# A change to a kernel

A Trainium2 kernel in raw Bass. Each change is traced through the code before it is run; then its result is given, and at the end why.

## The inputs

From the reference program:

~~~python
D_MODEL = 2048
BATCH = 1
SEQ = 512
DEPTH = 1
DEC_BATCH = 1
DEC_SEQ = 256
PAST_LEN = 128
ATTN_HEADS = 16
ATTN_HEAD_DIM = 128
ATTN_WIDTH = ATTN_HEADS * ATTN_HEAD_DIM
DILATED_PATTERNS = ((128, 1), (512, 4), (2048, 16))
N_BUCKETS = 32
BUCKET_MAX_DIST = 1024
SSM_HEADS = 32
SSM_HEAD_DIM = 64
SSM_WIDTH = SSM_HEADS * SSM_HEAD_DIM
SSM_GROUPS = 4
SSM_HEADS_PER_GROUP = SSM_HEADS // SSM_GROUPS
SSM_STATE = 128
CONV_WIDTH = 5
CHUNK = 128
CONV_CH = SSM_WIDTH + 2 * SSM_GROUPS * SSM_STATE
MIX_WIDTH = ATTN_WIDTH + SSM_WIDTH
IN_COLS = 4 * ATTN_WIDTH + SSM_WIDTH + CONV_CH + 2 * SSM_HEADS
EPS = 1e-6
kernel_name = "hybrid_dilated_attn_ssd_encoder"
_drawn_inputs = setup_inputs
def setup_inputs(seed: int = 0) -> dict:
    key = jax.random.key(seed)
    ks = jax.random.split(key, 16)
    f32 = jnp.float32
    dt0 = jnp.exp(jax.random.uniform(ks[8], (DEPTH, SSM_HEADS), f32) * (math.log(0.1) - math.log(0.001))
                  + math.log(0.001))
    dt1 = jnp.exp(jax.random.uniform(ks[9], (DEPTH, SSM_HEADS), f32) * (math.log(0.1) - math.log(0.001))
                  + math.log(0.001))
    return {
        "x_prompt": jax.random.normal(ks[0], (BATCH, SEQ, D_MODEL), f32),
        "x_sample": jax.random.normal(ks[1], (DEC_BATCH, DEC_SEQ, D_MODEL), f32),
        "pre_norm_g": 1.0 + 0.1 * jax.random.normal(ks[2], (DEPTH, D_MODEL), f32),
        "w_in": jax.random.normal(ks[3], (DEPTH, D_MODEL, IN_COLS), f32) * D_MODEL ** -0.5,
        "rel_bias_table": 0.5 * jax.random.normal(ks[4], (N_BUCKETS, ATTN_HEADS), f32),
        "attn_norm_g": 1.0 + 0.1 * jax.random.normal(ks[5], (DEPTH, ATTN_WIDTH), f32),
        "conv_w": jax.random.normal(ks[6], (DEPTH, CONV_WIDTH, CONV_CH), f32) * CONV_WIDTH ** -0.5,
        "conv_b": 0.02 * jax.random.normal(ks[7], (DEPTH, CONV_CH), f32),
        "dt_bias_fwd": dt0 + jnp.log(-jnp.expm1(-dt0)),
        "dt_bias_bwd": dt1 + jnp.log(-jnp.expm1(-dt1)),
        "a_log_fwd": jnp.log(jax.random.uniform(ks[10], (DEPTH, SSM_HEADS), f32, 1.0, 16.0)),
        "a_log_bwd": jnp.log(jax.random.uniform(ks[11], (DEPTH, SSM_HEADS), f32, 1.0, 16.0)),
        "d_skip": 1.0 + 0.1 * jax.random.normal(ks[12], (DEPTH, SSM_HEADS), f32),
        "ssm_norm_g": 1.0 + 0.1 * jax.random.normal(ks[13], (DEPTH, SSM_WIDTH), f32),
        "w_out": jax.random.normal(ks[14], (DEPTH, MIX_WIDTH, D_MODEL), f32) * MIX_WIDTH ** -0.5,
        "post_norm_g": 1.0 + 0.1 * jax.random.normal(ks[15], (DEPTH, D_MODEL), f32),
    }
def setup_inputs(seed=0):
    import zlib
    import numpy as np
    out = dict(_drawn_inputs(seed))
    spreads = {}
    factors = {'conv_b': 2.956}
    for name, (base, spread) in spreads.items():
        noise = np.random.default_rng([zlib.crc32(name.encode()), seed]).standard_normal(out[name].shape)
        drawn = base * np.exp(spread * noise) if base else spread * noise
        out[name] = __import__('jax').numpy.asarray(drawn.astype(out[name].dtype))
    for name, factor in factors.items():
        out[name] = (out[name] * factor).astype(out[name].dtype)
    return out
~~~

## The kernel

This version passes the check below. Parts that the changes do not touch are left out, as marked.

~~~python
import math
from contextlib import ExitStack
import numpy as np
import concourse.bass as bass
from concourse import mybir
P = 128
D_MODEL = 2048
SEQ, DEC_SEQ = 512, 256
T = SEQ + DEC_SEQ
HEADS, HEAD_DIM = 16, 128
WINDOWS = ((128, 1), (512, 4), (2048, 16))
N_BUCKETS, BUCKET_MAX_DIST = 32, 1024
SSM_HEADS, SSM_GROUPS = 32, 4
Q_SCALE = HEAD_DIM ** -0.5
# ... lines 15 to 17 left out
KT = D_MODEL // P
TT = T // P
PCH = SEQ // P
HALF_T = T // 2
KC = 4
NCH = KT // KC
# ... lines 24 to 37 stand in the diff
NC = CONV_TILES * NCH
HK = KT // 2
# ... lines 40 to 44 left out
STRIP = SEQ + 3 * P
BROW = 1024
# ... lines 47 to 54 left out
PAIRS = sum(r[3] for r in RUNS)
GRP = 4
STEPS = 32 // GRP
STEP_GROUPS = (4, 5, 6, 7, 0, 1, 2, 3)
# ... lines 59 to 76 left out
    count = sum(((rel % dil == 0) & (np.abs(rel) <= win // 2)).astype(np.int64) for win, dil in WINDOWS)
# ... lines 78 to 81 left out
def encoder(nc, x_prompt, x_sample, pre_g, w_in, rel_table, attn_g, conv_w, conv_b, dtb_f, dtb_b,
# ... lines 83 to 86 left out
    ds = bass.ds
    ctx = ExitStack()
    with ctx:
# ... lines 90 to 96 left out
        def sem(name):
            return ctx.enter_context(nc.semaphore(name))
# ... lines 99 to 106 left out
        q_hi, q_lo, k_hi, k_lo = (sb(n, [P, T], f32r) for n in ("q_hi", "q_lo", "k_hi", "k_lo"))
# ... lines 108 to 121 left out
        coef_cur, loc_cur, dt_cur = cur[:, 8:36], cur[:, 36:60], cur[:, 60:84]
# ... lines 123 to 135 left out
        at = [0]
# ... lines 137 to 140 left out
        XW = T + 8
        xs_raw = carve(XW)
        vT, v_tok, za, xsT, zs = (carve(T) for _ in range(5))
        strip = carve(STRIP)
# ... lines 145 to 149 left out
        decay = carve(4 * T)
        er = carve(2 * T)
        cb = carve(PAIRS * P + 2 * T)
# ... lines 153 to 157 left out
        oT = stage[:, probs_at + 2 * T:probs_at + 3 * T]
# ... lines 159 to 203 left out
        small_in, hot_in, brow_out = sem("small_in"), sem("hot_in"), sem("brow_out")
        strip_out = sem("strip_out")
# ... lines 206 to 217 left out
            "wsum_done", "half_done", "snap_done", "comb_done", "c21_done"))
# ... lines 219 to 225 stand in the diff
        bc_conved, bc_silu, pcb_ready, pcb_read, cb_stored = (sem(n) for n in (
# ... lines 227 to 232 left out
        strip_in, decay_in, er_in, cb_in = sem("strip_in"), sem("decay_in"), sem("er_in"), sem("cb_in")
        scores_ready, sscores_ready, pt_ready, pts_ready, pv_ready, vt_ready = (sem(n) for n in (
# ... lines 235 to 237 left out
        o_out, o_sq, att_gated, ua_stored, vt_out = (sem(n) for n in (
            "o_out", "o_sq", "att_gated", "ua_stored", "vt_out"))
        conved, xs_silu, xt_ready, xt_out, xsc_done, decay_arg, decay_exp, wmat_done = (sem(n) for n in (
            "conved", "xs_silu", "xt_ready", "xt_out", "xsc_done", "decay_arg", "decay_exp", "wmat_done"))
        off_ready, off_read, diag_ready, y_gated, ys_stored = (sem(n) for n in (
            "off_ready", "off_read", "diag_ready", "y_gated", "ys_stored"))
# ... lines 244 to 255 left out
        w_rows = w_in[0].rearrange("(k p) n -> p k n", p=P)
        w2_rows = w_out[0].rearrange("(k p) n -> p k n", p=P)
        win_chunk = lambda m: PRO_CHUNKS + m
        half_of = lambda p, n: NC + HP * p + n
        chunk_of = lambda i, m: NC + HTOT + IT_CHUNKS * i + m
        tile_of = lambda i, j: CONV_TILES + TILES * i + j
        parity_of = lambda ip, j: (1 + TILES * ip + j) % 2
# ... lines 263 to 269 left out
        def _(sp):
# ... lines 271 to 283 left out
            def load_w(n, col, c, width=P, waited=False):
                src = w_rows[:, c * KC:(c + 1) * KC, ds(col, width)]
                if not waited and (not isinstance(n, int) or n >= NCH):
                    sp.wait_ge(w_lo_done, n - NCH + 1)
                sp.dma_start(w_raw[:, c, :].rearrange("p (k n) -> p k n", k=KC)[:, :, 0:width], src
                             ).then_inc(w_in_s[c], 16)
# ... lines 290 to 299 left out
            sp.dma_start(brow_scr, brow).then_inc(brow_out, 16)
# ... lines 301 to 309 left out
            with sp.Fori(1, SSM_GROUPS) as g:
                gcol = sp.snap(g * P)
                for j, base in enumerate((COL_B, COL_C)):
                    for c in range(NCH):
# ... lines 314 to 324 stand in the diff
            def store_c1(p):
                dst = zx_scr[ds(p * (2 * P) + WIN * P, P), :]
# ... lines 327 to 431 left out
        def _(pe):
# ... lines 433 to 556 left out
            QK_PASSES = ((q_hi, k_hi), (q_hi, k_lo), (q_lo, k_hi))
            def slot(s, a, i):
# ... lines 559 to 564 stand in the diff
                                                    start=(n == 0), stop=(n == 2))
                        last.then_inc(scores_ready, 1)
                if a is not None and s == 1:
                    pe.wait_ge(biased, 6 * a + 1)
                    for t in range(2):
                        for n, (q, k) in enumerate(QK_PASSES):
                            last = nc.tensor.matmul(ps[:, 4, t * DEC_SEQ:(t + 1) * DEC_SEQ],
# ... lines 572 to 578 stand in the diff
                        for t in range(PCH):
# ... lines 580 to 586 stand in the diff
                        for t in range(2):
                            o = b * DEC_SEQ
                            last = nc.tensor.transpose(
# ... lines 590 to 596 stand in the diff
                        last = nc.tensor.matmul(ps[:, 5, :], v_tok[:, b * P:(b + 1) * P],
# ... lines 598 to 600 left out
                    for b in range(2):
                        last = nc.tensor.matmul(ps[:, 6, 0:DEC_SEQ], v_tok[:, SEQ + b * P:SEQ + (b + 1) * P],
# ... lines 603 to 609 stand in the diff
                            c = 3 * half + q
# ... lines 611 to 620 stand in the diff
                                continue
                            b, o = (bp, lc) if lc < PCH else (bs, lc - PCH)
                            for q in range(n):
                                pr = pair0 + q
                                last = nc.tensor.matmul(ps[:, b, o * P:(o + 1) * P], xsc[:, pr * P:(pr + 1) * P],
# ... lines 626 to 632 stand in the diff
                        b, o = (5, c) if c < PCH else (6, c - PCH)
                        for h in range(2):
                            last = nc.tensor.matmul(
                                ps[64 * h:64 * h + 64, b, o * P:(o + 1) * P],
                                x_tok[:, c * P + 64 * h:c * P + 64 * h + 64],
# ... lines 638 to 650 stand in the diff
                                                       vT[:, c * P:(c + 1) * P], ident)
                        last.then_inc(vt_ready, 1)
            for s in range(2 * WIN):
                j, half = divmod(s, 2)
# ... lines 655 to 681 left out
            def pair(p, pp):
                first = isinstance(p, int) and p == 0
                if not (isinstance(p, int) and p < 2):
                    pe.wait_ge(c21_done, p - 1)
                block_product(p, pp, 0, 0, y11, True)
                if first:
                    pe.wait_ge(t_lo_done, 1)
                    pe.wait_ge(tile_out, CONV_TILES)
                block_product(p, pp, 1, 2, t1, True)
                pe.wait_ge(snap_done, 3 * p + 1)
                if first:
                    pe.wait_ge(t_lo_done, 3)
                block_product(p, pp, 2, 0, t2, False)
                block_product(p, pp, 3, 1, y21, True)
                pe.wait_ge(snap_done, 3 * p + 3)
                block_product(p, pp, 4, 0, t3, False)
                block_product(p, pp, 5, 2, y22, False)
                pe.wait_ge(comb_done, 3 * p + 2)
                if first:
                    pe.wait_ge(t_lo_done, 4)
                block_product(p, pp, 6, 0, t4, False)
# ... lines 703 to 707 left out
            def iteration(i, ip, a):
                for s in range(IT_CHUNKS):
                    j, c = divmod(s, NCH)
                    if a is None and s == 0:
                        pe.wait_ge(comb_done, 3 * NP)
                        pe.wait_ge(y12_back, 2)
                    if a is None and s == NCH:
                        pe.wait_ge(c21_done, NP)
# ... lines 716 to 725 stand in the diff
                        last = nc.tensor.matmul(
                            ps[:, bank, :], m[par][:, k * T + t * P:k * T + (t + 1) * P],
# ... lines 728 to 741 left out
            def out_pair(pair):
                for par in range(2):
# ... lines 744 to 753 left out
                    for nb in range(NB):
                        unit = pair * (2 * NB) + (par * NB + nb)
                        if not (isinstance(unit, int) and unit == 0):
# ... lines 757 to 771 stand in the diff
            part(0, 0, 5, 5)
            out_pair(0)
            with pe.Fori(1, STEPS // 2 - 1) as pair:
                out_pair(pair)
            out_pair(STEPS // 2 - 1)
        @block.scalar
        def _(act):
# ... lines 779 to 793 left out
            def tile_ready(tile):
                act.wait_ge(tile_done, tile + 1)
            def tile_into(tile, parity, dst, func=ACT.Copy, scale=1.0):
                nc.scalar.activation(dst.rearrange("p (b t) -> p b t", b=2),
                                     ps[:, 2 * parity:2 * parity + 2, 0:HALF_T], func, scale=scale
                                     ).then_inc(tile_out, 1)
            def tile_hi(parity, dst, scale):
                nc.scalar.activation(dst[:, :].rearrange("p (b t) -> p b t", b=2),
                                     ps[:, 2 * parity:2 * parity + 2, 0:HALF_T], ACT.Copy, scale=scale
                                     ).then_inc(qk_hi_done, 1)
# ... lines 804 to 864 left out
            def rows_and_coefs():
# ... lines 866 to 872 left out
                act.dma_start(er_scr, er_rows).then_inc(rows_stored, 16)
                act.wait_ge(cum_ready, 3)
                nc.scalar.activation(coef[:, :], ps[:, 7, 0:PAIRS * 32], ACT.Exp).then_inc(coef_exp, 1)
            for s in range(2):
                for m in (2 * s + 4, 2 * s + 5):
                    split_hi(m, m % NCH, m // NCH)
                if s == 1:
# ... lines 880 to 885 left out
                    nc.scalar.activation(cur[0:1, 120:121], cur[0:1, 114:115], ACT.Copy).then_inc(tile_out, 1)
            act.wait_ge(h_lo_done, 2 * KT)
# ... lines 888 to 893 stand in the diff
# ... lines 894 to 897 left out
            def silu_of_gates(a):
                for dst, came in ((za, za_in), (zs, zs_in)):
# ... lines 900 to 931 stand in the diff
                    for t in range(PCH):
                        nc.scalar.activation(probs[:, t * SEQ:(t + 1) * SEQ], probs[:, t * SEQ:(t + 1) * SEQ], ACT.Exp,
                                             bias=nmx[:, t:t + 1], accum_out=lsum[:, t:t + 1]).then_inc(probs_exp, 1)
                if a is not None and s == 1:
# ... lines 936 to 938 left out
                    for t in range(2):
                        nc.scalar.activation(probs_s[:, t * DEC_SEQ:(t + 1) * DEC_SEQ],
# ... lines 941 to 965 stand in the diff
                    nc.scalar.activation(oT[:, SEQ:T], ps[:, 6, 0:DEC_SEQ], ACT.Copy).then_inc(o_out, 1)
# ... lines 967 to 1003 stand in the diff
            for s in range(2 * WIN):
                for m in (2 * s + 4, 2 * s + 5):
                    if m < WIN * NCH:
# ... lines 1007 to 1011 left out
                if s % 2:
# ... lines 1013 to 1017 left out
                    act.wait_ge(tile_out, PRO_TILES + w + 1)
                    act.dma_start(zx_scr[w * P:(w + 1) * P, :], win_buf[w % 2]).then_inc(win_out[w % 2], 16)
# ... lines 1020 to 1046 left out
            def pair(p, pp):
                first = isinstance(p, int) and p == 0
                for n in range(HP):
                    half_hi(p, pp, n)
                    if n == 2 and not first:
                        c21_of(p - 1, 1 - pp)
                    if n == 4:
                        if not first:
                            act.wait_ge(c1_out, 16 * p)
                        snapshot(p, pp, 0, 2, c1_buf[:, 0:HALF_T])
                    if n == 6:
                        if not first:
                            act.wait_ge(c2_out, 16 * p)
                        else:
                            act.wait_ge(win_out[1], 16 * (WIN // 2))
                        snapshot(p, pp, 2, 4, c2_buf[:, HALF_T:T])
                    if n == 8:
# ... lines 1064 to 1077 stand in the diff
                act.wait_ge(w_in_s[m], 16 * CONV_TILES + 16)
# ... lines 1079 to 1088 left out
            def iteration(i, ip, a, final=False):
                for s in range(IT_CHUNKS):
                    m = s + NCH
# ... lines 1092 to 1098 stand in the diff
                iteration(i, i % 2, i - 1, final=(i == HEADS - 1))
# ... lines 1100 to 1107 left out
            def m_split_first(k):
                act.wait_ge(u_first_in[k], 16)
                kt = STEP_GROUPS[0] * GRP + k
                nc.scalar.activation(m_hi[0][:, k * T:(k + 1) * T], u_first[k], ACT.Copy,
                                     scale=mix_cols[:, kt:kt + 1]).then_inc(m_hi_done, 1)
# ... lines 1113 to 1116 left out
            act.wait_ge(tile_done, CONV_TILES + TILES * HEADS)
            w2_split(0)
            for s in range(IT_CHUNKS):
# ... lines 1120 to 1129 stand in the diff
                    act.wait_ge(u_in, 16 * s)
# ... lines 1131 to 1133 left out
                nc.scalar.activation(m_hi[s % 2][:, k * T:(k + 1) * T], u_raw[:, k * T:(k + 1) * T], ACT.Copy,
                                     scale=mix_cols[:, kt:kt + 1]).then_inc(m_hi_done, 1)
# ... lines 1136 to 1160 left out
        def _(dve):
# ... lines 1162 to 1165 left out
            def settle():
                dve.wait_ge(dve_seq, seq[0] + seq[1])
# ... lines 1168 to 1211 left out
            def convolve(dst, src, tap, bias, done):
                W = T + 4
# ... lines 1214 to 1250 left out
            def tt(out, a, b, op):
                did(nc.vector.tensor_tensor(out, a, b, op))
# ... lines 1253 to 1332 left out
            def columns_of_heads(a):
                did(copy(coef_cur.rearrange("p (r h) -> p r h", h=2),
                         coef[:, :].rearrange("p (r h) -> p r h", h=32)[:, :, ds(a * 2, 2)]))
                for dst, src in ((loc_cur, loc_cols), (dt_cur, dt_cols)):
                    for d in range(2):
                        did(copy(dst[:, 12 * d:12 * d + 12].rearrange("p (h c) -> p c h", h=2),
                                 src[:, :].rearrange("p (c n) -> p c n", c=TT)[:, :, ds(a * 2 + 32 * d, 2)]))
# ... lines 1340 to 1358 stand in the diff
                    tt(part, part, own.unsqueeze(1).broadcast_to([P, 2, T]), ALU.mult)
                settle()
                nc.vector.tensor_tensor(decay[:, 0:2 * T], decay[:, 0:2 * T], decay[:, 2 * T:4 * T], ALU.add
                                        ).then_inc(wmat_done, 1)
            def tile_lo(n, parity, lo, hi, scale):
                dve.wait_ge(qk_hi_done, n + 1)
                nc.vector.scalar_tensor_tensor(
                    lo[:, :].rearrange("p (b t) -> p b t", b=2), ps[:, 2 * parity:2 * parity + 2, 0:HALF_T], scale,
# ... lines 1367 to 1375 stand in the diff
                if s == 0 and i is None:
                    dve.wait_ge(scores_ready, PCH * a + PCH)
                    dve.wait_ge(strip_in, 16 * a + 16)
                if s == 0 and i is not None:
                    columns_of_channels(a)
                    dve.wait_ge(scores_ready, PCH * a + PCH)
# ... lines 1382 to 1387 stand in the diff
                            out=probs[:, t * SEQ:(t + 1) * SEQ], in0=ps[:, 4 + t, :], in1=strip[:, o:o + SEQ],
                            scale=1.0, scalar=-3e38, op0=ALU.add, op1=ALU.max,
# ... lines 1390 to 1397 stand in the diff
                    did(nc.vector.reciprocal(rinv[:, 0:4], lsum[:, 0:4]))
                    for t in range(2):
                        o = SEQ - P - t * P
                        nc.vector.tensor_tensor_reduce(
                            out=probs_s[:, t * DEC_SEQ:(t + 1) * DEC_SEQ],
                            in0=ps[:, 4, t * DEC_SEQ:(t + 1) * DEC_SEQ], in1=strip[:, o:o + DEC_SEQ],
                            scale=1.0, scalar=-3e38, op0=ALU.add, op1=ALU.max,
# ... lines 1405 to 1411 left out
                if s == 2:
                    dve.wait_ge(probs_exp, 6 * a + 6)
                    did(nc.vector.reciprocal(rinv[:, 4:6], lsum[:, 4:6]))
                    settle()
                    for t in range(2):
# ... lines 1417 to 1437 stand in the diff
                        ins = nc.vector.tensor_tensor(
                            xsc[:, pair0 * P:(pair0 + n) * P].rearrange("p (r n) -> p r n", n=64),
                            x_tok[:, sc0 * P:(sc0 + n) * P].rearrange("p (r n) -> p r n", n=64),
# ... lines 1441 to 1451 stand in the diff
                    for d, bp, bs, p0, p1, q0 in ((0, 5, 6, P, SEQ, P), (1, 7, 4, 0, SEQ - P, 0)):
                        dve.wait_ge(off_ready, 2 * a + d + 1)
                        tt(ytmp[:, p0:p1], ps[:, bp, p0:p1], er[:, d * T + p0:d * T + p1], ALU.mult)
                        nc.vector.tensor_tensor(ytmp[:, SEQ + q0:SEQ + q0 + P], ps[:, bs, q0:q0 + P],
                                                er[:, d * T + SEQ + q0:d * T + SEQ + q0 + P], ALU.mult
                                                ).then_inc(off_read, 1)
                        settle()
                        tt(y[:, p0:p1], y[:, p0:p1], ytmp[:, p0:p1], ALU.add)
                        dve.wait_ge(off_read, 2 * a + d + 1)
# ... lines 1461 to 1467 stand in the diff
                    tt(y[:, SEQ:T], y[:, SEQ:T], ps[:, 6, 0:DEC_SEQ], ALU.add)
# ... lines 1469 to 1477 stand in the diff
            def t_lo_of(n, dst, src, hi):
                dve.wait_ge(t_hi_done, n)
                nc.vector.tensor_tensor(dst, src, hi.bitcast(f32), ALU.subtract).then_inc(t_lo_done, 1)
            def t_part(t, r):
                return t[r][:, :].rearrange("p (k t) -> p k t", t=HALF_T)
            def t_step(s):
                if s == 1:
# ... lines 1485 to 1488 left out
                    nc.vector.tensor_tensor(t_block(0), t_block(2), t_block(0), ALU.subtract).then_inc(t_sum, 1)
                if s == 4:
                    block_sum(t_block(1), 1, 1)
                    settle()
                    nc.vector.tensor_tensor(t_block(2), t_block(1), t_block(2), ALU.subtract).then_inc(t_sum, 1)
# ... lines 1494 to 1576 left out
            nc.vector.memset(xs_raw[:, 6 + T:8 + T], 0.0).then_inc(pads, 1)
            dve.wait_ge(c2_out, 16 * NP)
            did(nc.vector.memset(osq_sum[:, :], 0.0))
            def iteration(i, ip, a, final=False):
                for s in range(IT_CHUNKS):
                    m = s + NCH
# ... lines 1583 to 1589 stand in the diff
                        settle()
                        convolve_xs(i)
# ... lines 1592 to 1594 left out
            def w2_split(u):
                dve.wait_ge(w2_hi_done, u + 1)
                nc.vector.tensor_tensor(w2_lo[w2_slot(u)], w2_raw[u % 2] if u >= 2 else w2_first,
                                        w2_hi[w2_slot(u)].bitcast(f32),
                                        ALU.subtract).then_inc(w2_lo_done, 1)
            def m_split_first(k):
                dve.wait_ge(m_hi_done, k + 1)
                kt = STEP_GROUPS[0] * GRP + k
                nc.vector.scalar_tensor_tensor(
                    m_lo[0][:, k * T:(k + 1) * T], u_first[k], mix_cols[:, kt:kt + 1],
                    m_hi[0][:, k * T:(k + 1) * T].bitcast(f32), ALU.mult, ALU.subtract).then_inc(m_lo_done, 1)
                if k == 0:
                    nc.vector.tensor_tensor(ssum, u_first[0], u_first[0], ALU.mult).then_inc(usq_added, 1)
                else:
                    dve.wait_ge(usq_done, k)
                    dve.wait_ge(usq_added, k)
                    ins = nc.vector.tensor_tensor(ssum, ssum, usq_first, ALU.add)
                    ins.then_inc(ssum_ready if k == GRP - 1 else usq_added, 1)
            for s in range(IT_CHUNKS):
                step(s, HEADS - 1, None)
                if s == 1:
# ... lines 1616 to 1628 stand in the diff
            dve.wait_ge(m_hi_done, GRP)
            def m_split(s, k):
                dve.wait_ge(m_hi_done, GRP * s + k + 1)
                kt = STEP_GROUPS[s] * GRP + k
                nc.vector.scalar_tensor_tensor(
                    m_lo[s % 2][:, k * T:(k + 1) * T], u_raw[:, k * T:(k + 1) * T], mix_cols[:, kt:kt + 1],
                    m_hi[s % 2][:, k * T:(k + 1) * T].bitcast(f32), ALU.mult, ALU.subtract).then_inc(m_lo_done, 1)
# ... lines 1636 to 1704 left out
                    finish(n - 1)
# ... lines 1706 to 1712 stand in the diff
    from concourse.bass_utils import run_bass_kernel_spmd
# ... lines 1714 to 1728 left out
~~~

## The check

Each version is built for the chip and then run in the instruction-level simulator with its race detector on. The run must end, and the outputs must be finite and agree with the reference within bounds. A version can fail by a data race, a semaphore race, a deadlock, NaN or inf, wrong values, a read of memory that it has not written, or a refusal by the build. The simulator fills memory that was never written with NaN and refuses most reads of bytes that still belong to an earlier tile.

## Change 1, to the kernel above

~~~diff
--- before.py
+++ after.py
@@ -24,14 +24,14 @@
 SSM_TILES = 16
 COL_Q, COL_K, COL_V, COL_ZA, COL_ZS, COL_XS, COL_B, COL_C, COL_DT = (
     0, 2048, 4096, 6144, 8192, 10240, 12288, 12800, 13312)
-LOOP_COLS = (COL_V, COL_Q, COL_K)
-V, Q, K = range(3)
+LOOP_COLS = (COL_Q, COL_K)
+Q, K = range(2)
 TILES = len(LOOP_COLS)
 PRO_TILES = 2 * SSM_GROUPS + 1
 PRO_CHUNKS = PRO_TILES * NCH
 IT_CHUNKS = TILES * NCH
-GATE_TILES = 48
-ZX_ZA, ZX_ZS, ZX_XS = 0, 16, 32
+GATE_TILES = 64
+ZX_V, ZX_ZA, ZX_ZS, ZX_XS = 0, 16, 32, 48
 WIN = 4
 NP = (GATE_TILES - WIN) // 2
 CONV_TILES = PRO_TILES + WIN
@@ -219,7 +219,7 @@
         c1_out, c2_out, win_out = sem("c1_out"), sem("c2_out"), [sem(f"win_out{i}") for i in range(2)]
         y12_out, y12_in, y12_back = sem("y12_out"), sem("y12_in"), sem("y12_back")
         t_sum, t_hi_done, t_lo_done = sem("t_sum"), sem("t_hi_done"), sem("t_lo_done")
-        xs_in, za_in, zs_in, z_silu = sem("xs_in"), sem("za_in"), sem("zs_in"), sem("z_silu")
+        v_in, xs_in, za_in, zs_in, z_silu = (sem(n) for n in ("v_in", "xs_in", "za_in", "zs_in", "z_silu"))
         qk_hi_done = sem("qk_hi_done")
         tile_done, tile_out = sem("tile_done"), sem("tile_out")
         pads = sem("pads")
@@ -314,11 +314,11 @@
                         load_w(NCH + 2 * NCH * g + NCH * j + c, gcol + base, c)
             for m in range(WIN * NCH):
                 j, c = divmod(m, NCH)
-                load_w(win_chunk(m), COL_ZA + j * P, c)
+                load_w(win_chunk(m), COL_V + j * P, c)
             def load_raw(q, p, after=None, count=None):
                 kh, n = divmod(q, 2)
                 dst = (raw_a, raw_b, raw_c, raw_d)[q]
-                src = w_rows[:, kh * HK:(kh + 1) * HK, ds(p * (2 * P) + (COL_ZA + WIN * P + n * P), P)]
+                src = w_rows[:, kh * HK:(kh + 1) * HK, ds(p * (2 * P) + (COL_V + WIN * P + n * P), P)]
                 if after is not None:
                     sp.wait_ge(after, count)
                 sp.dma_start(dst.rearrange("p (k n) -> p k n", k=HK), src).then_inc(raw_in[q], 16)
@@ -559,6 +559,8 @@
                 if a is not None and s == 0:
                     pe.wait_ge(tile_out, tile_of(a, K) + 1)
                     pe.wait_ge(vt_out, 2 * a + 2)
+                    if not isinstance(a, int) or a > 0:
+                        pe.wait_ge(y_gated, a)
                     for t in range(PCH):
                         for n, (q, k) in enumerate(QK_PASSES):
                             last = nc.tensor.matmul(ps[:, 4 + t, :], q[:, t * P:(t + 1) * P], k[:, 0:SEQ],
@@ -572,7 +574,7 @@
                                                     q[:, SEQ + t * P:SEQ + (t + 1) * P], k[:, SEQ:T],
                                                     start=(n == 0), stop=(n == 2))
                     last.then_inc(sscores_ready, 1)
-                if a is not None and s == 3:
+                if a is not None and s == 2:
                     pe.wait_ge(normed, 6 * a + 4)
                     pe.wait_ge(biased, 6 * a + 6)
                     for b in range(PCH):
@@ -580,7 +582,7 @@
                             last = nc.tensor.transpose(ps[:, 4 + b, t * P:(t + 1) * P],
                                                        probs[:, t * SEQ + b * P:t * SEQ + (b + 1) * P], ident)
                         last.then_inc(pt_ready, 1)
-                if a is not None and s == 4:
+                if a is not None and s == 3:
                     pe.wait_ge(normed, 6 * a + 6)
                     pe.wait_ge(pt_out_act, 2 * a + 1)
                     for b in range(2):
@@ -590,7 +592,7 @@
                                 ps[:, 4, o + t * P:o + (t + 1) * P],
                                 probs_s[:, t * DEC_SEQ + b * P:t * DEC_SEQ + (b + 1) * P], ident)
                     last.then_inc(pts_ready, 1)
-                if a is not None and s == 5:
+                if a is not None and s == 3:
                     pe.wait_ge(pt_out_act, 2 * a + 2)
                     pe.wait_ge(pt_out_dve, 2 * a + 2)
                     for b in range(PCH):
@@ -603,7 +605,7 @@
                                                 pT_s[:, b * DEC_SEQ:(b + 1) * DEC_SEQ],
                                                 start=(b == 0), stop=(b == 1))
                     last.then_inc(pv_ready, 1)
-                if a is not None and s == 6:
+                if a is not None and s == 4:
                     pe.wait_ge(xs_silu, a + 1)
                     for half, bank in ((0, 7), (1, 4)):
                         for q in range(3):
@@ -611,10 +613,12 @@
                             last = nc.tensor.transpose(ps[:, bank, q * P:(q + 1) * P],
                                                        xsT[:, c * P:(c + 1) * P], ident)
                         last.then_inc(xt_ready, 1)
-                if a is not None and s == 8:
+                if a is not None and s == 6:
                     pe.wait_ge(o_out, 2 * a + 2)
                     pe.wait_ge(xsc_done, a + 1)
-                    pe.wait_ge(cb_in, 16 * a + 16)
+                    pe.wait_ge(cb_in, 16 * (a // 4) + 16)
+                    if i is not None:
+                        pe.wait_ge(vt_out, 2 * i + 2)
                     for d, (bp, bs) in enumerate(((5, 6), (7, 4))):
                         for rd, lc, sc0, n, pair0 in RUNS:
                             if rd != d:
@@ -626,7 +630,7 @@
                                                         cb[:, pr * P:(pr + 1) * P], start=(q == 0),
                                                         stop=(q == n - 1))
                         last.then_inc(off_ready, 1)
-                if a is not None and s == 10:
+                if a is not None and s == 7:
                     pe.wait_ge(off_read, 2 * a + 1)
                     pe.wait_ge(wmat_done, a + 1)
                     for c in range(TT):
@@ -638,13 +642,11 @@
                                 decay[:, h * T + c * P:h * T + (c + 1) * P], start=True, stop=True)
                         if c in (PCH - 1, TT - 1):
                             last.then_inc(diag_ready, 1)
-                if a is not None and s == 11:
-                    pe.wait_ge(y_gated, a + 1)
-                if i is not None and s == 11:
-                    pe.wait_ge(tile_out, tile_of(i, V) + 1)
+                if i is not None and s == 5:
+                    pe.wait_ge(v_in, 16 * i + 16)
                     if a is not None:
-                        pe.wait_ge(off_read, 2 * a + 2)
-                    for half, bank in ((0, 7), (1, 4)):
+                        pe.wait_ge(o_out, 2 * a + 2)
+                    for half, bank in ((0, 5), (1, 6)):
                         for q in range(3):
                             c = 3 * half + q
                             last = nc.tensor.transpose(ps[:, bank, q * P:(q + 1) * P],
@@ -716,10 +718,10 @@
                     gemm_chunk(chunk_of(i, s), tile_of(i, j), parity_of(ip, j), c)
                     slot(s, a, i)
             iteration(0, 0, None)
-            with pe.Fori(0, HEADS // 2 - 1) as g:
+            iteration(1, 1, 0)
+            with pe.Fori(1, HEADS // 2) as g:
+                iteration(2 * g, 0, 2 * g - 1)
                 iteration(2 * g + 1, 1, 2 * g)
-                iteration(2 * g + 2, 0, 2 * g + 1)
-            iteration(HEADS - 1, 1, HEADS - 2)
             def part(par, slot, bank, t):
                 for k in range(GRP):
                     for p, (m, w) in enumerate(((m_hi, w2_hi), (m_hi, w2_lo), (m_lo, w2_hi))):
@@ -757,15 +759,15 @@
                             out_unit(step, par, unit, nb)
             for s in range(IT_CHUNKS):
                 slot(s, HEADS - 1, None)
-                if s == 6:
+                if s == 4:
                     pe.wait_ge(tile_out, CONV_TILES + TILES * HEADS)
                     pe.wait_ge(m_lo_done, GRP)
                     pe.wait_ge(w2_lo_done, 1)
                     part(0, 0, 0, 0)
                     part(0, 0, 1, 1)
-                if s == 8:
+                if s == 6:
                     part(0, 0, 2, 2)
-                if s == 10:
+                if s == 7:
                     part(0, 0, 3, 3)
             sums_of_squares(0)
             part(0, 0, 4, 4)
@@ -888,6 +890,15 @@
             for q, h in enumerate((h_hi, h_lo)):
                 act.dma_start(y12_scr[q * P:(q + 1) * P, :].rearrange("p (k t) -> p k t", k=HK),
                               h_block(h, 0, 1).bitcast(f32)).then_inc(y12_out, 16)
+            def make_strip(h, part):
+                r = h * P + part * (P // 2)
+                act.dma_start(strip_scr[r:r + P // 2, :],
+                              bass.AP(brow_scr.tensor, h * BROW + P - 1 - part * (P // 2), [[-1, P // 2], [1, STRIP]])
+                              ).then_inc(strip_out, 16)
+            act.wait_ge(brow_out, 16)
+            for h in range(2):
+                for part in range(2):
+                    make_strip(h, part)
             bc_steps(0, None)
             with act.Fori(0, SSM_GROUPS - 1) as g:
                 bc_steps(g + 1, g)
@@ -900,32 +911,40 @@
                     act.wait_ge(came, 16 * a + 16)
                     nc.scalar.activation(dst, dst, ACT.Silu).then_inc(z_silu, 1)
             def exp_of_decays(a):
+                act.wait_ge(decay_in, 16 * a + 16)
+                for r in range(24):
+                    ins = nc.scalar.activation(decay[:, r * P:(r + 1) * P], decay[:, r * P:(r + 1) * P], ACT.Relu,
+                                               bias=loc_cur[:, r:r + 1], scale=-1.0)
+                ins.then_inc(decay_arg, 1)
                 act.wait_ge(decay_arg, a + 1)
-                nc.scalar.activation(decay, decay, ACT.Exp).then_inc(decay_exp, 1)
+                nc.scalar.activation(decay, decay, ACT.Exp, scale=-1.0).then_inc(decay_exp, 1)
             def load_decays(a):
                 act.dma_start(decay.rearrange("p (d n) -> p d n", d=2),
-                              loc_scr.rearrange("(d h) t -> d (h t)", d=2)[:, ds(a * 2 * T, 2 * T)]
+                              loc_scr.rearrange("(d h) t -> d (h t)", d=2)[:, a * 2 * T:(a + 1) * 2 * T]
                               .partition_broadcast(P)).then_inc(decay_in, 16)
                 for h in range(2):
                     act.dma_start(er[64 * h:64 * h + 64, :].rearrange("p (d n) -> p d n", d=2),
-                                  er_scr.rearrange("(d h) t -> d (h t)", d=2)[:, ds(a * 2 * T + h * T, T)]
+                                  er_scr.rearrange("(d h) t -> d (h t)", d=2)[:, (2 * a + h) * T:(2 * a + h + 1) * T]
                                   .partition_broadcast(64)).then_inc(er_in, 16)
-                act.dma_start(cb, cb_scr[ds((a // 4) * P, P), :]).then_inc(cb_in, 16)
+                if a % 4 == 0:
+                    act.dma_start(cb, cb_scr[a // 4 * P:(a // 4 + 1) * P, :]).then_inc(cb_in, 16)
             def load_strip(i):
-                act.dma_start(strip, strip_scr[ds(i * P, P), :]).then_inc(strip_in, 16)
-            def load_gate(dst, base, i, done):
-                act.dma_start(dst, zx_scr[ds(i * P + base * P, P), :]).then_inc(done, 16)
+                act.wait_ge(strip_out, 32 * i + 32)
+                act.dma_start(strip, strip_scr[i * P:(i + 1) * P, :]).then_inc(strip_in, 16)
+            def load_zx(dst, base, i, done):
+                act.dma_start(dst, zx_scr[(i + base) * P:(i + base + 1) * P, :]).then_inc(done, 16)
             def load_xs(i):
-                act.dma_start(xs_raw[:, 2:2 + SEQ], zx_scr[ds(i * P + ZX_XS * P, P), 0:SEQ]).then_inc(xs_in, 16)
-                act.dma_start(xs_raw[:, 6 + SEQ:6 + T], zx_scr[ds(i * P + ZX_XS * P, P), SEQ:T]).then_inc(xs_in, 16)
+                row = (i + ZX_XS) * P
+                act.dma_start(xs_raw[:, 2:2 + SEQ], zx_scr[row:row + P, 0:SEQ]).then_inc(xs_in, 16)
+                act.dma_start(xs_raw[:, 6 + SEQ:6 + T], zx_scr[row:row + P, SEQ:T]).then_inc(xs_in, 16)
             def step(s, a, i, ip=0):
                 if a is None and s == 0:
                     act.wait_ge(pads, 3)
+                    load_zx(vT, ZX_V, 0, v_in)
                     load_xs(0)
-                    act.wait_ge(strip_out, 16 * (HEADS // 2))
                     load_strip(0)
-                    load_gate(za, ZX_ZA, 0, za_in)
-                    load_gate(zs, ZX_ZS, 0, zs_in)
+                    load_zx(za, ZX_ZA, 0, za_in)
+                    load_zx(zs, ZX_ZS, 0, zs_in)
                     load_decays(0)
                 if a is not None and s == 0:
                     act.wait_ge(negmax, 2 * a + 1)
@@ -941,25 +960,24 @@
                                              probs_s[:, t * DEC_SEQ:(t + 1) * DEC_SEQ], ACT.Exp,
                                              bias=nmx[:, PCH + t:PCH + t + 1],
                                              accum_out=lsum[:, PCH + t:PCH + t + 1]).then_inc(probs_exp, 1)
-                if a is not None and i is None and s == 1:
                     exp_of_decays(a)
-                if i is not None and s == 3:
-                    tile_ready(tile_of(i, V))
-                    act.wait_ge(tile_out, tile_of(i, V))
-                    tile_into(tile_of(i, V), parity_of(ip, V), vT)
-                if a is not None and s == 3:
+                if a is not None and s == 2:
                     for b in range(2):
                         act.wait_ge(pt_ready, 4 * a + b + 1)
                         nc.scalar.activation(pT[:, b * SEQ:(b + 1) * SEQ], ps[:, 4 + b, :], ACT.Copy
                                              ).then_inc(pt_out_act, 1)
-                if a is not None and s == 4:
+                if i is not None and s == 3:
+                    tile_ready(tile_of(i, Q))
+                    if a is not None:
+                        act.wait_ge(sscores_ready, a + 1)
+                    tile_hi(parity_of(ip, Q), q_hi, Q_SCALE)
+                if a is not None and s == 3:
                     act.wait_ge(pts_ready, a + 1)
                     nc.scalar.activation(pT_s, ps[:, 4, :], ACT.Copy).then_inc(pts_out, 1)
                     silu_of_gates(a)
                     if i is not None:
                         silu_of_xs(a)
                         load_xs(i)
-                if a is not None and s == 5:
                     act.wait_ge(pv_ready, 2 * a + 1)
                     nc.scalar.activation(oT[:, 0:SEQ], ps[:, 5, :], ACT.Copy).then_inc(o_out, 1)
                     act.wait_ge(pv_ready, 2 * a + 2)
@@ -967,37 +985,37 @@
                     act.wait_ge(o_out, 2 * a + 2)
                     act.wait_ge(xs_silu, a + 1)
                     nc.scalar.activation(sqT[:, 0:T], oT, ACT.Square).then_inc(o_sq, 1)
-                if a is not None and s == 6:
+                if a is not None and s == 4:
                     for half, bank in ((0, 7), (1, 4)):
                         act.wait_ge(xt_ready, 2 * a + half + 1)
                         nc.scalar.activation(x_tok[:, half * HALF_T:(half + 1) * HALF_T], ps[:, bank, 0:HALF_T],
                                              ACT.Copy).then_inc(xt_out, 1)
-                    if i is not None:
-                        exp_of_decays(a)
-                    act.wait_ge(att_gated, a + 1)
-                    act.dma_start(u_scr[ds(a * P, P), :], oT).then_inc(ua_stored, 16)
-                    if i is not None:
-                        load_gate(za, ZX_ZA, i, za_in)
-                if i is not None and s == 7:
-                    tile_ready(tile_of(i, Q))
-                    if a is not None:
-                        act.wait_ge(sscores_ready, a + 1)
-                    tile_hi(parity_of(ip, Q), q_hi, Q_SCALE)
-                if a is not None and s == 9:
-                    act.wait_ge(ua_stored, 16 * a + 16)
-                if a is not None and s == 10:
-                    act.wait_ge(y_gated, a + 1)
-                    act.dma_start(u_scr[ds((a + HEADS) * P, P), :], y).then_inc(ys_stored, 16)
-                    if i is not None:
-                        load_gate(zs, ZX_ZS, i, zs_in)
-                        load_decays(i)
-                if i is not None and s == 11:
-                    tile_ready(tile_of(i, K))
-                    tile_hi(parity_of(ip, K), k_hi, 1.0)
-                    for half, bank in ((0, 7), (1, 4)):
+                if i is not None and s == 5:
+                    for half, bank in ((0, 5), (1, 6)):
                         act.wait_ge(vt_ready, 2 * i + half + 1)
                         nc.scalar.activation(v_tok[:, half * HALF_T:(half + 1) * HALF_T], ps[:, bank, 0:HALF_T],
                                              ACT.Copy).then_inc(vt_out, 1)
+                    if i + 1 < HEADS:
+                        load_zx(vT, ZX_V, i + 1, v_in)
+                        if i > 0:
+                            for part in range(2):
+                                make_strip(i + 1, part)
+                if a is not None and s == 5:
+                    act.wait_ge(att_gated, a + 1)
+                    act.dma_start(u_scr[a * P:(a + 1) * P, :], oT).then_inc(ua_stored, 16)
+                    if i is not None:
+                        load_zx(za, ZX_ZA, i, za_in)
+                if a is not None and s == 6:
+                    act.wait_ge(ua_stored, 16 * a + 16)
+                if i is not None and s == 7:
+                    tile_ready(tile_of(i, K))
+                    tile_hi(parity_of(ip, K), k_hi, 1.0)
+                if a is not None and s == 7:
+                    act.wait_ge(y_gated, a + 1)
+                    act.dma_start(u_scr[(a + HEADS) * P:(a + HEADS + 1) * P, :], y).then_inc(ys_stored, 16)
+                    if i is not None:
+                        load_decays(i)
+                        load_zx(zs, ZX_ZS, i, zs_in)
             def t_hi_of(n, dst, src):
                 act.wait_ge(t_sum, n)
                 nc.scalar.activation(dst, src, ACT.Copy).then_inc(t_hi_done, 1)
@@ -1064,14 +1082,9 @@
                         snapshot(p, pp, 0, 6, c1_buf[:, HALF_T:T])
                     if first and n == 3:
                         t_hi_of(4, h_block(h_hi, 0, 1), h_block(h_lo_f, 0, 1))
-            def make_strips(h):
-                act.dma_start(strip_scr[h * P:(h + 2) * P, :],
-                              bass.AP(brow_scr.tensor, h * BROW + P - 1, [[BROW, 2], [-1, P], [1, STRIP]])
-                              ).then_inc(strip_out, 16)
-            for p in range(HEADS // 2):
-                pair(p, p % 2)
-                make_strips(2 * p)
-            with act.Fori(HEADS // 4, NP // 2) as g:
+            pair(0, 0)
+            pair(1, 1)
+            with act.Fori(1, NP // 2) as g:
                 pair(2 * g, 0)
                 pair(2 * g + 1, 1)
             def split_first(m):
@@ -1092,7 +1105,7 @@
                     if not (final and m >= IT_CHUNKS):
                         split_hi(chunk_of(i, m), m % NCH, tile_of(i, m // NCH))
                     step(s, a, i, ip)
-                    if final and s == 11:
+                    if final and s == 7:
                         silu_of_xs(i)
             iteration(0, 0, None)
             for i in range(1, HEADS):
@@ -1120,10 +1133,10 @@
                 step(s, HEADS - 1, None)
                 if s == 1:
                     m_split_first(0)
-                if s == 4:
+                if s == 3:
                     for k in range(1, GRP):
                         m_split_first(k)
-                if s == 7:
+                if s == 5:
                     w2_split(1)
             def m_split(s, k):
                 if k == 0:
@@ -1340,19 +1353,13 @@
             def convolve_xs(a):
                 dve.wait_ge(xs_in, 32 * a + 32)
                 convolve(conv, xs_raw, lambda k: tap_cur[:, k:k + 1], bias_cur, conved)
-            def decay_exponents(a):
-                dve.wait_ge(decay_in, 16 * a + 16)
-                dv = decay.rearrange("p (r n) -> p r n", n=P)
-                tt(dv, dv, loc_cur.unsqueeze(2).broadcast_to([P, 24, P]), ALU.subtract)
-                settle()
-                nc.vector.tensor_scalar(decay, decay, 0.0, None, ALU.min).then_inc(decay_arg, 1)
             def decay_times_dt(a):
                 dve.wait_ge(decay_exp, a + 1)
                 dv = decay.rearrange("p (r n) -> p r n", n=P)
                 tt(dv, dv, dt_cur.unsqueeze(2).broadcast_to([P, 24, P]), ALU.mult)
             def weights_in_chunks(a):
                 settle()
-                dve.wait_ge(cb_in, 16 * a + 16)
+                dve.wait_ge(cb_in, 16 * (a // 4) + 16)
                 for d in range(2):
                     part = decay[:, 2 * T * d:2 * T * (d + 1)].rearrange("p (h n) -> p h n", h=2)
                     own = cb[:, PAIRS * P + T * d:PAIRS * P + T * (d + 1)]
@@ -1367,9 +1374,9 @@
                     hi[:, :].bitcast(f32).rearrange("p (b t) -> p b t", b=2), ALU.mult, ALU.subtract
                     ).then_inc(tile_out, 1)
             def step(s, a, i, ip=0):
+                if i is not None and s == 3:
+                    tile_lo(2 * i, parity_of(ip, Q), q_lo, q_hi, Q_SCALE)
                 if i is not None and s == 7:
-                    tile_lo(2 * i, parity_of(ip, Q), q_lo, q_hi, Q_SCALE)
-                if i is not None and s == 11:
                     tile_lo(2 * i + 1, parity_of(ip, K), k_lo, k_hi, 1.0)
                 if a is None:
                     return
@@ -1382,6 +1389,9 @@
                     dve.wait_ge(strip_in, 16 * a + 16)
                     columns_of_heads(a)
                 if s == 0:
+                    if a > 0:
+                        dve.wait_ge(ys_stored, 16 * a)
+                        dve.wait_ge(ua_stored, 16 * a)
                     for t in range(PCH):
                         o = SEQ - P - t * P
                         nc.vector.tensor_tensor_reduce(
@@ -1390,8 +1400,6 @@
                             accum_out=mx[:, t:t + 1]).then_inc(biased, 1)
                     dve.wait_ge(biased, 6 * a + 4)
                     nc.vector.tensor_scalar(nmx[:, 0:4], mx[:, 0:4], -1.0, None, ALU.mult).then_inc(negmax, 1)
-                    if i is None:
-                        decay_exponents(a)
                 if s == 1:
                     dve.wait_ge(sscores_ready, a + 1)
                     dve.wait_ge(probs_exp, 6 * a + 4)
@@ -1417,21 +1425,21 @@
                         nc.vector.tensor_scalar(probs_s[:, t * DEC_SEQ:(t + 1) * DEC_SEQ],
                                                 probs_s[:, t * DEC_SEQ:(t + 1) * DEC_SEQ],
                                                 rinv[:, 4 + t:5 + t], None, ALU.mult).then_inc(normed, 1)
-                    if i is not None:
-                        convolve_xs(a)
-                if s == 3:
                     for b in (2, 3):
                         dve.wait_ge(pt_ready, 4 * a + b + 1)
                         copy(pT[:, b * SEQ:(b + 1) * SEQ], ps[:, 4 + b, :]).then_inc(pt_out_dve, 1)
                     if i is not None:
-                        decay_exponents(a)
-                if s == 5:
+                        convolve_xs(a)
+                if s == 3:
+                    decay_times_dt(a)
+                if s == 4:
+                    weights_in_chunks(a)
                     dve.wait_ge(o_sq, a + 1)
                     tt(osq_sum[:, :], osq_sum[:, :], sqT[:, 0:T], ALU.add)
                     settle()
                     dve.wait_ge(z_silu, 2 * a + 1)
                     nc.vector.tensor_tensor(oT, oT, za, ALU.mult).then_inc(att_gated, 1)
-                if s == 6:
+                if s == 5:
                     dve.wait_ge(xt_out, 2 * a + 2)
                     dve.wait_ge(pv_ready, 2 * a + 1)
                     for d, lc, sc0, n, pair0 in RUNS:
@@ -1441,11 +1449,7 @@
                             coef_cur[:, 2 * pair0:2 * (pair0 + n)].unsqueeze(2).broadcast_to([P, 2 * n, 64]),
                             ALU.mult)
                     ins.then_inc(xsc_done, 1)
-                    if i is not None:
-                        decay_times_dt(a)
-                if s == 7 and i is not None:
-                    weights_in_chunks(a)
-                if s == 8:
+                if s == 6:
                     dve.wait_ge(xs_silu, a + 1)
                     did(nc.vector.tensor_scalar(y, xsT, skip_cur, None, ALU.mult))
                     dve.wait_ge(er_in, 32 * a + 32)
@@ -1461,7 +1465,7 @@
                         tt(y[:, SEQ + q0:SEQ + q0 + P], y[:, SEQ + q0:SEQ + q0 + P],
                            ytmp[:, SEQ + q0:SEQ + q0 + P], ALU.add)
                         settle()
-                if s == 10:
+                if s == 7:
                     dve.wait_ge(diag_ready, 2 * a + 1)
                     tt(y[:, 0:SEQ], y[:, 0:SEQ], ps[:, 5, :], ALU.add)
                     dve.wait_ge(diag_ready, 2 * a + 2)
@@ -1469,9 +1473,6 @@
                     settle()
                     dve.wait_ge(z_silu, 2 * a + 2)
                     nc.vector.tensor_tensor(y, y, zs, ALU.mult).then_inc(y_gated, 1)
-                if s == 11:
-                    dve.wait_ge(ys_stored, 16 * a + 16)
-                    dve.wait_ge(ua_stored, 16 * a + 16)
             def block_sum(dst, kh, th):
                 did(nc.vector.tensor_tensor(dst, h_block(h_hi, kh, th).bitcast(f32), h_block(h_lo, kh, th).bitcast(f32),
                                             ALU.add))
@@ -1583,7 +1584,7 @@
                     if not (final and m >= IT_CHUNKS):
                         split_lo(chunk_of(i, m), m % NCH)
                     step(s, a, i, ip)
-                    if final and s == 11:
+                    if final and s == 7:
                         dve.wait_ge(y_gated, i)
                         columns_of_channels(i)
                         columns_of_heads(i)
@@ -1616,13 +1617,9 @@
                     w2_split(0)
                     m_split_first(0)
                 if s == 3:
-                    decay_times_dt(HEADS - 1)
-                if s == 4:
                     for k in range(1, GRP):
                         m_split_first(k)
-                if s == 6:
-                    weights_in_chunks(HEADS - 1)
-                if s == 10:
+                if s == 7:
                     w2_split(1)
             dve.wait_ge(ua_stored, 16 * HEADS)
             dve.wait_ge(m_lo_done, GRP)
@@ -1706,7 +1703,7 @@
             finish(len(LAST_ORDER) - 1)
 _INS = ["x_prompt", "x_sample", "pre_norm_g", "w_in", "rel_bias_table", "attn_norm_g", "conv_w", "conv_b",
         "dt_bias_fwd", "dt_bias_bwd", "a_log_fwd", "a_log_bwd", "d_skip", "ssm_norm_g", "w_out", "post_norm_g"]
-_SCRATCH = [("zx_scr", (48 * 128, 768)), ("y12_scr", (2 * 128, 3072)), ("u_scr", (2 * 16 * 128, 768)), ("brow_scr", (16, 1024)), ("strip_scr", (16 * 128, 896)),
+_SCRATCH = [("zx_scr", (64 * 128, 768)), ("y12_scr", (2 * 128, 3072)), ("u_scr", (2 * 16 * 128, 768)), ("brow_scr", (16, 1024)), ("strip_scr", (16 * 128, 896)),
             ("loc_scr", (64, 768)), ("er_scr", (64, 768)), ("cb_scr", (4 * 128, PAIRS * 128 + 2 * 768))]
 def kernel(**inputs):
     import concourse.bacc as bacc
~~~

### Trace

1. The hunks in order.
 - Constants: V leaves `LOOP_COLS`, TILES 3→2, IT_CHUNKS 12→8, GATE_TILES 48→64, and zx rows shift.
 - New `v_in`; prologue loads start at COL_V.
 - PE slots: scores gain a `y_gated` wait; the later stages move to s=2..7; V transposes go to banks 5 and 6 at s=5; `cb_in` counts per four heads; the Fori is re-paired.
 - The tail parts move to s=4, 6, 7.
 - ACT: `make_strip` halves on `strip_out`; decay arguments move to ACT; loads become static; vT comes by DMA; `make_strips` goes and the pair loop changes.
 - DVE: `decay_exponents` goes, stages move, and the waits on `ys_stored`/`ua_stored` move to s=0.
 - `zx_scr` grows to 64*128 rows.

2. Are the columns still contiguous? V 4096, za 6144, zs 8192 and xs 10240 are 2048 apart, or 16 tiles each. The 64 tiles therefore map to zx rows 0, 16, 32 and 48, matching ZX_V, ZX_ZA, ZX_ZS, ZX_XS and the new scratch shape. NP = (64-4)/2 = 30; `pair(0,0)`, `pair(1,1)` and Fori(1,15) cover pairs 0..29. CONV_TILES stays 13.

3. Parity: tile 13+2i+j has parity (1+j)%2, and `parity_of(ip, j)` gives (1+2ip+j)%2, the same. Q takes banks 2-3 and K banks 0-1. Q's four chunks end at s=3, where `tile_hi(parity_of(ip, Q), ...)` now stands; K's end at s=7. Tile counts are two per head, both incremented by `tile_lo`. Overwriting q_hi at s=3 follows `sscores_ready, a + 1`, so head a's score reads have ended. This closes.

4. Vector of PE heads: `iteration(0)`, `iteration(1,1,0)`, then g=1..7 gives 2..15 with a = 1..14. The tail serves a=15. `16 * (a // 4) + 16` asks 16 for a=0..3, 32 for a=4 and 64 for a=15. `load_decays` issues cb at 0, 4, 8, 12, those at 4, 8 and 12 after `y_gated` of the preceding head, so one cb load is outstanding and its readers are done. Consistent.

5. PSUM at the new positions.
 - s=0 scores write banks 4-7. For a=1 the wait `y_gated, 1` follows DVE's last reads of banks 5 and 6 and, earlier in DVE order, of 7 and 4.
 - s=2 transposes wait for `biased, 6 * a + 6`, ending DVE score reads.
 - s=3 PV into bank 5 waits `pt_out_act, 2a+2`, and `pt_out_dve` covers 6 and 7.
 - s=5 V transposes into 5 and 6 wait `o_out, 2a+2`, ACT's reads of those banks.
 - s=6 off products wait `vt_out, 2i+2` for 5/6 and `xsc_done`, which follows `xt_out`, for 7/4.
 - s=7 diag waits `off_read, 2a+1`.
 Each bank's last reader is named by a wait.

6. Does the decay rewrite keep its values and order? Relu with scale -1 and bias loc gives max(loc-d, 0); Exp with scale -1 gives exp(min(d-loc, 0)), the former result. `loc_cur` is written by `columns_of_heads(a)` before `negmax`, which ACT has waited for at s=0. The 24 Relus end in `decay_arg`, waited before Exp; ACT is strict FIFO. DVE takes `decay_exp` at s=3, then `wmat_done` at s=4, before PE's s=7. Reloading decay at ACT s=7 follows `y_gated, a + 1`, hence the diag reads. That closes.

7. vT: head 0 is loaded after `pads, 3`; head i+1 after both `vt_ready` of head i. PE's `v_in, 16 * i + 16` is reached while only i+1 loads have been issued, so each target is a full count. v_tok is overwritten after PV, since PE's s=5 transposes stand behind `o_out`. oT and probs share storage by `probs_at`; DVE s=0 now waits `ys_stored, 16 * a` and `ua_stored, 16 * a` before writing probs. For a=1 both are 16, all stores issued. Good.

8. Does any wait form a cycle? At s=3 PE needs `normed, 6a+6` from DVE s=2, which needs `probs_exp, 6a+6` from ACT s=1. DVE s=2 needs `pt_ready` 3 and 4 from PE s=2, which needs only DVE s=1. ACT s=3 needs `conved`, from DVE s=2. DVE s=4 needs `o_sq`, from ACT s=3. In the tail, DVE s=3 needs `m_hi_done`, from ACT s=3, whose PE partners at s=3 precede `part`. No cycle is visible.

9. `make_strip`: source offset h*1024+127-64*part, stepping -1 over 64 rows, gives row r offset 127-r, as before. The largest element is 127+895 = 1022 < 1024. ACT waits `brow_out, 16` first. Bytes are right.

10. Is each `strip_out` target a full count? The block
`for h in range(2):` / `for part in range(2):` / `make_strip(h, part)`
issues four DMAs, 64 in total, with no wait between them. The first consumer is `load_strip(0)`: `act.wait_ge(strip_out, 32 * i + 32)`, so 32 of 64. Two of the four DMAs are head 1's. The Trainium skill (DMA page) states that DMAs on one queue are not completed in order and that two in flight sharing one semaphore can let a partial-count wait pass before the earlier one has landed. Unless something that ACT has waited for before `load_strip(0)` shows the strips landed, increments from head 1's halves can meet the 32 while a half of head 0 is still unwritten. The old code waited `16 * (HEADS // 2)`, everything issued.

11. Could something else order it? Between the block and `load_strip(0)` stand the bc steps and thirty pairs, a long time, but time is not an order. The waits printed there name `win_out`, `c1_out`, `c2_out`, `pads` and others, none of which is incremented by a strip DMA, though `win_out` is incremented by later DMAs of ACT's own queue. Later heads: `load_strip(1)` asks 64. `make_strip(2)` is issued at iteration 1, s=5; the call site of `load_strip(i)` is left out, but if it precedes s=5, 64 is full. Then `load_strip(2)` asks 96 with 96 issued. Only head 0's wait asks for less than was issued.

12. Ranking: every space, bank and count check otherwise closes, save this one. If nothing that ACT waited for shows the strips landed, the ambiguity exists on every schedule as a matter of semaphores, since four increments serve a target of 32; stale bytes would need an unlikely delay, so wrong values are not expected. The forecast is a semaphore race at `load_strip(0)`. The remaining doubt is whether the detector counts DMAs of one queue as ordered; the kernel's own split semaphores (`win_out` by parity, `u_first_in[k]`) lean against that.

Verdict before the run: it fails with a semaphore race (chance of passing: 30 in 100).

### Result

The version was refused by the build.

~~~text
ValueError: I-6106: neuron-cc cannot compile the DMA traced at kernel.py:895. Its source access pattern on brow_scr is [[-1, 64], [1, 896]] ([step, count] in elements, after Bass reshaped it to match the other side), starting at element 127. Dim 0 has a step of -1, and only a later dim may step backwards through DRAM. Issue one DMA for each step of dim 0, or copy in forward order and reorder afterwards (a matmul with a flipped identity reverses the partitions of finite values).
  line 1724, in kernel: r = run_bass_kernel_spmd(nc, [arrays], core_ids=[0])
~~~

## Trying a fix

The build refuses the DMA at kernel.py:895, the one in `make_strip`. Its source `[[-1, P // 2], [1, STRIP]]` is the message's `[[-1, 64], [1, 896]]`. For head 0, part 0 the offset is 0 + 128 - 1 - 0 = 127, the element named. Splitting the work by head and half removed the old outer `[BROW, 2]`, so the backward step became dim 0. Every call shares the fault. The repair chosen here is to keep a forward dim outside the -1 step, still spread the strips over the iterations, and keep exact counts. One DMA for two heads does this, at heads 0, 2, ..., 14; one per row would need 128 DMAs a head. It also removes the partial target of step 10: head `i` needs `16 * (i // 2) + 16`.

~~~diff
--- before.py
+++ after.py
@@ -891,13 +891,10 @@
                 act.dma_start(y12_scr[q * P:(q + 1) * P, :].rearrange("p (k t) -> p k t", k=HK),
                               h_block(h, 0, 1).bitcast(f32)).then_inc(y12_out, 16)
-            def make_strip(h, part):
-                r = h * P + part * (P // 2)
-                act.dma_start(strip_scr[r:r + P // 2, :],
-                              bass.AP(brow_scr.tensor, h * BROW + P - 1 - part * (P // 2), [[-1, P // 2], [1, STRIP]])
+            def make_strips(h):
+                act.dma_start(strip_scr[h * P:(h + 2) * P, :],
+                              bass.AP(brow_scr.tensor, h * BROW + P - 1, [[BROW, 2], [-1, P], [1, STRIP]])
                               ).then_inc(strip_out, 16)
             act.wait_ge(brow_out, 16)
-            for h in range(2):
-                for part in range(2):
-                    make_strip(h, part)
+            make_strips(0)
             bc_steps(0, None)
             with act.Fori(0, SSM_GROUPS - 1) as g:
@@ -930,5 +927,5 @@
                     act.dma_start(cb, cb_scr[a // 4 * P:(a // 4 + 1) * P, :]).then_inc(cb_in, 16)
             def load_strip(i):
-                act.wait_ge(strip_out, 32 * i + 32)
+                act.wait_ge(strip_out, 16 * (i // 2) + 16)
                 act.dma_start(strip, strip_scr[i * P:(i + 1) * P, :]).then_inc(strip_in, 16)
             def load_zx(dst, base, i, done):
@@ -998,7 +995,6 @@
                     if i + 1 < HEADS:
                         load_zx(vT, ZX_V, i + 1, v_in)
-                        if i > 0:
-                            for part in range(2):
-                                make_strip(i + 1, part)
+                        if i % 2:
+                            make_strips(i + 1)
                 if a is not None and s == 5:
                     act.wait_ge(att_gated, a + 1)
~~~

The two-head access pattern is the one the passing kernel used, so this refusal should go. Calls at `i` = 1, 3, ..., 13 make heads 2 to 15, eight DMAs in all. If `load_strip(i)` stands before s=5, as is likely, every target equals all increments issued. The new risk is small; the larger one is a hidden fault in the moved stages, such as `convolve_xs` in the final s=7 without the old store waits, or the early load of `vT`. Chance of passing: 57 in 100.

The patched version failed with a data race.

~~~text
PsumBankConflict: PSUM bank conflict (core 0): DVE READ(ps) and the earlier PE WRITE(ps) both use PSUM bank 6, partitions 0-31, and nothing orders them: the earlier instruction is PE instruction #10889 and engine DVE is only synchronized with PE instructions through #10874. Two engines may not access one 2048-byte PSUM bank within the same 32-partition quadrant at the same time, reads included and whether or not their bytes overlap (here partitions 0-127 on PE and 0-127 on DVE): the bank is one single-ported RAM per partition and the hardware does not arbitrate. On trn2 the NEFF runs to completion and NRT reports TRAINIUM_NC_ERROR_TYPE_PSUM_COLLISION (NRT_EXEC_COMPLETED_WITH_ERR, code 1004), a colliding read can return corrupted data and a colliding Activation or DVE write is mostly dropped; measured for every pairing of a PE write, an Activation read or write and a DVE read or write in one block, clean across quadrants and across banks. Order the two with a semaphore wait, or put them on different banks. (neuron-cc's scheduler fences such pairs, in a pass concourse does not run; Til
~~~

### A second try, on top of the first

The refusal at `brow_scr` is gone; the run shows another fault it hid. DVE reads bank 6 for head 15's diagonal part at s=7, `ps[:, 6, 0:DEC_SEQ]`, ordered by `diag_ready`, likely PE #10874. PE then runs `part(0, 0, 3, 3)`, twelve matmuls in bank 3, and `sums_of_squares(0)`, whose left-out body likely holds #10889 and writes bank 6. The change deleted the PE wait `y_gated, a + 1` at s=11. Its replacement at s=0 serves only a next head, and head 15 has none. PE must therefore wait `y_gated, HEADS` before `sums_of_squares(0)`, which also covers bank 5. The same slip on DVE: `ys_stored, 16 * a + 16` moved to the next head's s=0 and is lost for the last `y` store, so it returns beside the remaining `ua_stored, 16 * HEADS`. The message is cut after its explanation.

~~~diff
--- before.py
+++ after.py
@@ -770,4 +770,5 @@
                 if s == 7:
                     part(0, 0, 3, 3)
+            pe.wait_ge(y_gated, HEADS)
             sums_of_squares(0)
             part(0, 0, 4, 4)
@@ -1619,4 +1620,5 @@
                     w2_split(1)
             dve.wait_ge(ua_stored, 16 * HEADS)
+            dve.wait_ge(ys_stored, 16 * HEADS)
             dve.wait_ge(m_lo_done, GRP)
             dve.wait_ge(m_hi_done, GRP)
~~~

`y_gated` rises once a head, so `HEADS` is reached after DVE's last reads of banks 5 and 6. DVE needs only diagonal products already issued, so PE's wait closes no cycle. `ys_stored` reaches `16 * HEADS` through ACT's s=7 store, which waits only for that `y_gated`. The conflict lies in the tail, so the moved stages of the earlier heads seem sound. What remains is a further fault in the output phase or in the values. Chance of passing: 82 in 100.

The patched version passed the check.

The run confirms that the two patches together satisfy the check; the patched version was not run on a chip. They cure the refusal and order bank 6. "DVE needs only diagonal products" is false: `y_gated` also needs `z_silu, 2 * a + 2`, from ACT's s=3. The writer in `sums_of_squares(0)` was a guess at left-out lines. The `ys_stored` wait was not tested alone. Given up: strips in halves per head.

## Why change 1 failed

The refusal's rule comes from the message: through DRAM, only a later dim may step backwards. Before the change the leading dim `[BROW, 2]`, two heads in one DMA, kept the -1 step behind it.

The second fault has its own rule: two engines may not access one PSUM bank in the same quadrant unless something orders them, reads included. A wait moved to the next head's s=0 orders nothing after the last head.

On a chip. The build refuses this version, so no program exists and nothing reaches a chip.

The trace in hindsight. Step 9 has its numbers right and missed the refusal. It checked values and bounds and closed with "Bytes are right", as if a correct address sequence were a legal access pattern. The removed `[[BROW, 2], [-1, P], [1, STRIP]]` beside the new `[[-1, P // 2], [1, STRIP]]` showed that the leading dim had vanished; that difference was not asked about.

Steps 10 to 12 put the fault in `act.wait_ge(strip_out, 32 * i + 32)`. The count is right: 64 issued, 32 awaited. No run reached that wait. The patched version does not have the partial target: `16 * (i // 2) + 16` asks for 16 at head 0, all that `make_strips(0)` gives.

Step 5 closed with "Each bank's last reader is named by a wait". That was checked from slot to slot, but not past the last head. The removed `pe.wait_ge(y_gated, a + 1)` at s=11 had also stood between head 15's reads and the code after the slots, and the first try's run met a bank conflict. With that, step 12's "every space, bank and count check otherwise closes" is false as well.

Step 7 did not follow the `ys_stored` waits to the end either. At s=0 they reach 16 * 15 = 240, the stores of heads 0 to 14, while the removed wait at s=11 also covered head 15. The patched version restores it; whether its absence fails was not run.

To carry over. When a DMA with a hand-built DRAM access pattern is split into smaller ones, compare the dim lists before and after: a negative step that was legal behind a leading dim is refused by the build once it becomes dim 0. When a wait moves from the end of one iteration to the start of the next, check what now orders the last iteration against the code that follows it.
